# A change to a kernel

A Trainium2 kernel in Tile for eight cores. Each change is traced through the code before it is run; then its result is given, and at the end why.

## The inputs

From the reference program:

~~~python
D_MODEL = 1024
BATCH = 1
SEQ = 256
DEPTH = 2
HEAD_DIM = 64
A_HEADS = 8
A_KV_RANK = 128
IDX_HEADS = 4
IDX_DIM = 64
IDX_TOPK_MAX = 256
B_HEADS = 8
C_HEADS = 16
MOBA_BLOCK = 256
MOBA_TOPK = 3
Q_BLOCK = 128
D_FF = -(-8 * D_MODEL // (3 * 256)) * 256
DEEPNORM_ALPHA = (2 * DEPTH) ** 0.25
DEEPNORM_BETA = (8 * DEPTH) ** -0.25
EVEN_IN = A_HEADS * HEAD_DIM + A_KV_RANK + IDX_HEADS * IDX_DIM + IDX_DIM + IDX_HEADS + 3 * B_HEADS * HEAD_DIM
ODD_IN = 3 * C_HEADS * HEAD_DIM
NEG = -1e30
kernel_name = "hybrid_dsa_stickbreak_moba_deepnorm"
_drawn_inputs = setup_float32
def setup_float32(seed: int = 0) -> dict:
    key = jax.random.key(0)
    ks = jax.random.split(key, 16)
    n_even = (DEPTH + 1) // 2
    n_odd = DEPTH // 2
    f32 = jnp.float32
    nrm = lambda k, shp, s: jax.random.normal(k, shp, f32) * s
    return {
        "x": jax.random.normal(ks[0], (BATCH, SEQ, D_MODEL), f32),
        "even_w_in": nrm(ks[1], (n_even, D_MODEL, EVEN_IN), D_MODEL ** -0.5),
        "even_kv_norm": 1.0 + nrm(ks[2], (n_even, A_KV_RANK), 0.05),
        "even_w_uk": nrm(ks[3], (n_even, A_HEADS, HEAD_DIM, A_KV_RANK), A_KV_RANK ** -0.5),
        "even_w_uv": nrm(ks[4], (n_even, A_HEADS, A_KV_RANK, HEAD_DIM), A_KV_RANK ** -0.5),
        "even_w_out": nrm(ks[5], (n_even, D_MODEL, D_MODEL), D_MODEL ** -0.5 * DEEPNORM_BETA),
        "odd_w_in": nrm(ks[6], (n_odd, D_MODEL, ODD_IN), D_MODEL ** -0.5),
        "odd_w_out": nrm(ks[7], (n_odd, D_MODEL, D_MODEL), D_MODEL ** -0.5 * DEEPNORM_BETA),
        "ln_mix_g": 1.0 + nrm(ks[8], (DEPTH, D_MODEL), 0.05),
        "ln_mix_b": nrm(ks[9], (DEPTH, D_MODEL), 0.02),
        "ffn_gate": nrm(ks[10], (DEPTH, D_MODEL, D_FF), D_MODEL ** -0.5),
        "ffn_up": nrm(ks[11], (DEPTH, D_MODEL, D_FF), D_MODEL ** -0.5),
        "ffn_down": nrm(ks[12], (DEPTH, D_FF, D_MODEL), D_FF ** -0.5 * DEEPNORM_BETA),
        "ln_ffn_g": 1.0 + nrm(ks[13], (DEPTH, D_MODEL), 0.05),
        "ln_ffn_b": nrm(ks[14], (DEPTH, D_MODEL), 0.02),
    }
def setup_float32(seed=0):
    import zlib
    import numpy as np
    out = dict(_drawn_inputs(seed))
    spreads = {}
    factors = {'even_kv_norm': 8.0}
    for name, (base, spread) in spreads.items():
        noise = np.random.default_rng([zlib.crc32(name.encode()), seed]).standard_normal(out[name].shape)
        drawn = base * np.exp(spread * noise) if base else spread * noise
        out[name] = __import__('jax').numpy.asarray(drawn.astype(out[name].dtype))
    for name, factor in factors.items():
        out[name] = (out[name] * factor).astype(out[name].dtype)
    return out
def setup_inputs():
    return {k: jnp.asarray(v).astype(jnp.bfloat16) for k, v in setup_float32(0).items()}
~~~

## The kernel

This version passes the check below.

~~~python
import numpy as np
import ml_dtypes
import concourse.bass as bass
from concourse import mybir
AF = mybir.ActivationFunctionType
ALU = mybir.AluOpType
AX = mybir.AxisListType
BF = mybir.dt.bfloat16
F32 = mybir.dt.float32
NEG = -1e30
SELV = -3e38
ALPHA = 4 ** 0.25
ALL = ("core_a", "core_b", "hbm")
RG = [list(range(8))]
def input_shard_spec():
    return {
        "even_w_uk": (None, ALL, None, None),
        "even_w_uv": (None, ALL, None, None),
        "ffn_gate": (None, None, ALL),
        "ffn_up": (None, None, ALL),
    }
def _consts():
    bf = ml_dtypes.bfloat16
    q = np.arange(128)
    ident = np.eye(128, dtype=np.float32)
    causal = np.where(q[None, :] <= q[:, None], 0.0, NEG)
    strict = np.where(q[None, :] < q[:, None], 0.0, NEG)
    a_hi = np.float32(bf(ALPHA))
    a_lo = np.float32(bf(ALPHA - a_hi))
    shared = np.concatenate(
        [ident, causal, strict, np.full((128, 128), 1.0 / 1024), np.full((128, 128), 1.0 / 128),
         ident * a_hi, ident * a_lo], axis=1).astype(np.float32).astype(bf)
    aug = np.zeros((8, 2, 3 * 128 + 256), np.float32)
    for r in range(8):
        sl = [2.0 ** -(r + 1), 2.0 ** (-(2 * r + 1) / 2), 2.0 ** (-(2 * r + 2) / 2)]
        for i, s in enumerate(sl):
            hi = np.float32(bf(np.float32(s)))
            lo = np.float32(bf(np.float32(s) - hi))
            aug[r, 0, i * 128:(i + 1) * 128] = hi
            aug[r, 1, i * 128:(i + 1) * 128] = lo
        aug[r, :, 384:] = np.arange(256)
    aug = aug.astype(bf)
    cm = np.zeros((8, 32, 384), np.float32)
    cm[:, np.arange(128) % 32, 256 + np.arange(128)] = 1.0
    for r in range(8):
        qq = 16 * r + np.arange(32) % 16 + 128 * (np.arange(32) // 16)
        cm[r, :, 0:256] = np.where(np.arange(256)[None, :] <= qq[:, None], 0.0, NEG)
    lane = np.arange(128)
    d = np.zeros((128, 36), np.float32)
    d[lane, lane % 32] = 1.0
    d[lane, 32 + lane // 32] = 1.0
    return shared, aug, cm, d
def kernel(tc, ins, outs):
    nc = tc.nc
    V, A, G, T = nc.vector, nc.scalar, nc.gpsimd, nc.tensor
    shared_np, aug_np, cm_np, d_np = _consts()
    shared_d = nc.inline_tensor(shared_np, name="k_shared")
    aug_d = nc.inline_tensor(aug_np, name="k_aug")
    cm_d = nc.inline_tensor(cm_np, name="k_cm")
    d_d = nc.inline_tensor(d_np, name="k_delta")
    x, out = ins["x"], outs[0]
    win, wodd = ins["even_w_in"], ins["odd_w_in"]
    with tc.sbuf_pool(name="sb", bufs=1) as P, tc.psum_pool(name="ps", bufs=8) as PP:
        def ps(dt=F32):
            return PP.tile([128, 512 if dt == F32 else 1024], dt, name="psb", tag="ps")
        def sb(shape, dt, name, **kw):
            return P.tile(shape, dt, name=name, **kw)
        pid_s = nc.sync.partition_id()
        pid_a = nc.scalar.partition_id()
        cst = sb([128, 7 * 128], BF, "cst")
        nc.scalar.dma_start(out=cst[:], in_=shared_d[:, :])
        xo = sb([32, 1024], BF, "xo")
        nc.scalar.dma_start(out=xo[:], in_=x[0, bass.ds(pid_a * 32, 32), :])
        xq = sb([32, 1024], BF, "xq")
        for t in range(2):
            nc.scalar.dma_start(out=xq[16 * t:16 * t + 16, :], in_=x[0, bass.ds(pid_a * 16 + 128 * t, 16), :])
        xa = sb([128, 2, 1024], BF, "xa")
        xr = x[0].rearrange("(t p) f -> p t f", p=128)
        nc.sync.dma_start(out=xa[:], in_=xr)
        wi = sb([128, 8, 324], BF, "wi")
        winr = win[0].rearrange("(c p) f -> p c f", p=128)
        nc.sync.dma_start(out=wi[:], in_=winr[:, :, 640:964])
        dd = sb([128, 36], F32, "dd")
        nc.scalar.dma_start(out=dd[:], in_=d_d[:, :])
        cmt = sb([32, 384], F32, "cmt")
        nc.scalar.dma_start(out=cmt[:], in_=cm_d[bass.ds(pid_a, 1)].rearrange("a p f -> (a p) f"))
        aug = sb([2, 640], BF, "aug")
        nc.scalar.dma_start(out=aug[:], in_=aug_d[bass.ds(pid_a, 1)].rearrange("a p f -> (a p) f"))
        rows = sb([65, 128], BF, "rows")
        for i, nm in enumerate(("ln_mix_g", "ln_mix_b", "ln_ffn_g", "ln_ffn_b")):
            nc.scalar.dma_start(out=rows[16 * i:16 * i + 16, :], in_=ins[nm].rearrange("l (c p) -> (l c) p", p=128))
        nc.scalar.dma_start(out=rows[64:65, :], in_=ins["even_kv_norm"][:, :])
        wuk = sb([64, 128], BF, "wuk")
        nc.scalar.dma_start(out=wuk[:], in_=ins["even_w_uk"][0, 0])
        wuv = sb([128, 64], BF, "wuv")
        nc.scalar.dma_start(out=wuv[:], in_=ins["even_w_uv"][0, 0])
        wb = sb([128, 8, 4, 64], BF, "wb")
        for j, off in enumerate((964, 1476, 1988, 0)):
            nc.sync.dma_start(out=wb[:, :, j, :], in_=winr[:, :, bass.ds(pid_s * 64 + off, 64)])
        wc = sb([128, 8, 128], BF, "wc")
        nc.sync.dma_start(out=wc[:], in_=winr[:, :, 512:640])
        def load_wout(src, perm):
            w = sb([128, 8, 1024], BF, "wout", tag="wout")
            if perm:
                nc.sync.dma_start(out=w[0:64], in_=src[0:512, :].rearrange("(c p) f -> p c f", p=64))
                nc.sync.dma_start(out=w[64:128], in_=src[512:1024, :].rearrange("(c p) f -> p c f", p=64))
            else:
                sr = src.rearrange("(c p) f -> p c f", p=128)
                nc.sync.dma_start(out=w[:, 0:4], in_=sr[:, 0:4])
                nc.sync.dma_start(out=w[:, 4:8], in_=sr[:, 4:8])
            return w
        def load_gu(l):
            wg = sb([128, 8, 352], BF, "wg", tag="wg")
            wu = sb([128, 8, 352], BF, "wu", tag="wu")
            nc.sync.dma_start(out=wg[:], in_=ins["ffn_gate"][l].rearrange("(c p) f -> p c f", p=128))
            nc.sync.dma_start(out=wu[:], in_=ins["ffn_up"][l].rearrange("(c p) f -> p c f", p=128))
            return wg, wu
        def load_wd(l):
            w = [P.tile([128, 8, 1024], BF, name="wd%d_%d" % (l, k), tag="wd", bufs=4) for k in range(3)]
            src = ins["ffn_down"][l].rearrange("(r f) n -> f r n", r=8)
            for k in range(3):
                n = 128 if k < 2 else 96
                for g in range(2):
                    nc.sync.dma_start(out=w[k][0:n, 4 * g:4 * g + 4], in_=src[128 * k:128 * k + n, 4 * g:4 * g + 4, :])
            return w
        wout0 = load_wout(ins["even_w_out"][0], True)
        wg0, wu0 = load_gu(0)
        wd0 = load_wd(0)
        wo = sb([128, 8, 3, 128], BF, "wo")
        wor = wodd[0].rearrange("(c p) f -> p c f", p=128)
        for j in range(3):
            nc.sync.dma_start(out=wo[:, :, j, :], in_=wor[:, :, bass.ds(pid_s * 128 + 1024 * j, 128)])
        ident = cst[:, 0:128]
        causal = cst[:, 128:256]
        strict = cst[:, 256:384]
        o1024 = cst[:, 384:512]
        o128 = cst[:, 512:640]
        ahi = cst[:, 640:768]
        alo = cst[:, 768:896]
        neghalf = sb([128, 256], F32, "neghalf")
        G.memset(neghalf[:], -0.5)
        penr = [sb([128, 256], BF, "penr%d" % t) for t in range(2)]
        orv = [sb([128, 8, 32], BF, "orv%d" % l) for l in range(2)]
        hr = [sb([128, 8, 8, 32], BF, "hr%d" % l) for l in range(3)]
        fr = [[sb([128, 8, 32], BF, "fr%d_%d" % (l, k)) for k in range(3)] for l in range(2)]
        outr = sb([128, 8, 256], BF, "outr")
        shared = [t[:] for t in penr] + [t[:] for t in orv] + [t[:] for t in hr] + [t[:] for l in fr for t in l] + [outr[:]]
        with tc.collective(replica_groups=RG, shared_outs=shared, sems=14) as cc:
            sems = list(cc.sems)
            def bcast(dst, src, **kw):
                s = sems.pop(0)
                inc = cc.remote_dma_broadcast_einops(dst, src, remote_sem=s, **kw)
                dd_ = dst.to_physical() if isinstance(dst, bass.MultiPartitionAP) else dst
                cc.wait_inc(s, inc, acquire=[dd_])
            xoT = sb([128, 8, 32], BF, "xoT")
            pt = ps(BF)
            for c in range(8):
                T.transpose(pt[:, 32 * c:32 * c + 32], xo[:, 128 * c:128 * c + 128], ident[0:32, 0:32])
            A.copy(xoT[:].rearrange("p c t -> p (c t)"), pt[:, 0:256])
            xqT = sb([128, 8, 32], BF, "xqT")
            pt = ps(BF)
            for c in range(8):
                T.transpose(pt[:, 32 * c:32 * c + 32], xq[:, 128 * c:128 * c + 128], ident[0:32, 0:32])
            V.tensor_copy(xqT[:].rearrange("p c t -> p (c t)"), pt[:, 0:256])
            xT = sb([128, 8, 256], BF, "xT")
            for g in range(2):
                pt = ps(BF)
                for c in range(4):
                    for t in range(2):
                        T.transpose(pt[:, 256 * c + 128 * t:256 * c + 128 * t + 128],
                                    xa[:, t, 128 * (4 * g + c):128 * (4 * g + c) + 128], ident)
                dst = xT[:, 4 * g:4 * g + 4, :].rearrange("p c t -> p (c t)")
                V.tensor_copy(dst[:, 0:512], pt[:, 0:512])
                A.copy(dst[:, 512:1024], pt[:, 512:1024])
            pq = ps()
            for h in range(4):
                for c in range(8):
                    T.matmul(pq[0:64, 32 * h:32 * h + 32], lhsT=wi[:, c, 64 * h:64 * h + 64], rhs=xqT[:, c, :],
                             start=(c == 0), stop=(c == 7))
            qi = sb([64, 128], F32, "qi")
            V.tensor_copy(qi[:], pq[0:64, 0:128])
            pw = ps()
            for c in range(8):
                T.matmul(pw[0:32, 0:4], lhsT=xqT[:, c, :], rhs=wi[:, c, 320:324], start=(c == 0), stop=(c == 7))
            w4 = sb([32, 4], F32, "w4")
            V.tensor_copy(w4[:], pw[0:32, 0:4])
            T.matmul(pw[:, 8:12], lhsT=cmt[:, 256:384], rhs=w4[:], start=True, stop=True)
            wl4 = sb([128, 4], F32, "wl4")
            wl = sb([128, 1], F32, "wl")
            V.scalar_tensor_tensor(wl4[:], pw[:, 8:12], 1.0, dd[:, 32:36], ALU.mult, ALU.mult, accum_out=wl[:])
            pk = ps()
            for c in range(8):
                T.matmul(pk[0:64, 0:256], lhsT=wi[:, c, 256:320], rhs=xT[:, c, :], start=(c == 0), stop=(c == 7))
            ki = sb([64, 256], F32, "ki")
            V.tensor_copy(ki[:], pk[0:64, 0:256])
            pd = ps()
            T.matmul(pd[:, 0:256], lhsT=qi[:], rhs=ki[:], start=True, stop=True)
            rl = sb([128, 256], F32, "rl")
            V.tensor_scalar(rl[:], pd[:, 0:256], 0.0, wl[:], ALU.max, ALU.mult)
            pi = ps()
            T.matmul(pi[0:32, 0:256], lhsT=dd[:, 0:32], rhs=rl[:], start=True, stop=True)
            work = sb([32, 256], F32, "work")
            V.tensor_tensor(work[:], pi[0:32, 0:256], cmt[:, 0:256], ALU.add)
            m8 = sb([32, 8, 8], F32, "m8")
            for i in range(8):
                V.max(m8[:, i, :], work[:])
                V.match_replace(work[:], m8[:, i, :], work[:], SELV)
            pen = sb([32, 256], BF, "pen")
            V.tensor_scalar(pen[:], work[:], -2e38, NEG, ALU.is_gt, ALU.mult)
            for t in range(2):
                bcast(penr[t][:], pen[16 * t:16 * t + 16, :], repeat="R q k -> S (R q) k")
            pr = ps(BF)
            T.transpose(pr[:, 0:65], rows[:], ident[0:65, 0:65])
            lnv = sb([128, 65], F32, "lnv")
            A.copy(lnv[:], pr[:, 0:65])
            T.transpose(pr[:, 128:192], wuk[:], ident[0:64, 0:64])
            wukT = sb([128, 64], BF, "wukT")
            A.copy(wukT[:], pr[:, 128:192])
            qk2 = sb([128, 256], BF, "qk2")
            kb = sb([64, 256], BF, "kb")
            p1 = ps()
            for c in range(8):
                T.matmul(p1[0:64, 0:256], lhsT=wb[:, c, 0, :], rhs=xT[:, c, :], start=(c == 0), stop=(c == 7))
            qb = sb([64, 256], BF, "qb")
            A.activation(qb[:], p1[0:64, 0:256], AF.Copy, scale=0.125)
            p1 = ps()
            for c in range(8):
                T.matmul(p1[0:64, 0:256], lhsT=wb[:, c, 1, :], rhs=xT[:, c, :], start=(c == 0), stop=(c == 7))
            A.copy(kb[:], p1[0:64, 0:256])
            vb = sb([128, 2, 64], BF, "vb")
            pv = ps()
            for t in range(2):
                for c in range(8):
                    T.matmul(pv[:, 64 * t:64 * t + 64], lhsT=xT[:, c, 128 * t:128 * t + 128], rhs=wb[:, c, 2, :],
                             start=(c == 0), stop=(c == 7))
            A.copy(vb[:].rearrange("p t d -> p (t d)"), pv[:, 0:128])
            ost = sb([128, 256], BF, "ost")
            pT = [sb([128, 3, 128], BF, "pTs%d" % i) for i in range(2)]
            sticks = []
            for t in range(2):
                K = 128 * (t + 1)
                pz = ps()
                T.matmul(pz[:, 0:K], lhsT=qb[:, 128 * t:128 * t + 128], rhs=kb[:, 0:K], start=True, stop=False)
                T.matmul(pz[:, K - 128:K], lhsT=ident, rhs=strict, start=False, stop=True)
                u = sb([128, K], F32, "u%d" % t)
                A.activation(u[:], pz[:, 0:K], AF.Tanh, scale=0.5)
                G.tensor_scalar(u[:], u[:], -0.5, 0.5, ALU.mult, ALU.add)
                sc = sb([128, K + 1], F32, "sc%d" % t)
                G.memset(sc[:, K:K + 1], 1.0)
                V.tensor_tensor_scan(sc[:, 0:K][:, ::-1], u[:, ::-1], neghalf[:, 0:K], 1.0, ALU.mult, ALU.max)
                a = sb([128, K], BF, "a%d" % t)
                G.tensor_tensor(a[:], sc[:, 1:K + 1], sc[:, 0:K], ALU.subtract)
                sticks.append(a)
            def pv_out(ps_list, v_of, dst):
                pass
            pA = ps()
            for t in range(2):
                for j in range(t + 1):
                    T.matmul(pA[:, 128 * (t + j):128 * (t + j) + 128], lhsT=sticks[t][:, 128 * j:128 * j + 128], rhs=ident,
                             start=True, stop=True)
            A.copy(pT[0][:].rearrange("p a b -> p (a b)"), pA[:, 0:384])
            pO = ps()
            T.matmul(pO[64:128, 0:128], lhsT=vb[:, 0, :], rhs=pT[0][:, 0, :], start=True, stop=True)
            T.matmul(pO[64:128, 128:256], lhsT=vb[:, 0, :], rhs=pT[0][:, 1, :], start=True, stop=False)
            T.matmul(pO[64:128, 128:256], lhsT=vb[:, 1, :], rhs=pT[0][:, 2, :], start=False, stop=True)
            A.copy(ost[64:128, :], pO[64:128, 0:256])
            p1 = ps()
            for c in range(8):
                T.matmul(p1[0:64, 0:256], lhsT=wb[:, c, 3, :], rhs=xT[:, c, :], start=(c == 0), stop=(c == 7))
            qa = sb([64, 256], BF, "qa")
            A.activation(qa[:], p1[0:64, 0:256], AF.Copy, scale=0.125)
            pc = ps()
            for c in range(8):
                T.matmul(pc[:, 0:256], lhsT=wc[:, c, :], rhs=xT[:, c, :], start=(c == 0), stop=(c == 7))
            csq = sb([128, 256], BF, "csq")
            A.activation(csq[:], pc[:, 0:256], AF.Square)
            pss = ps()
            T.matmul(pss[:, 0:256], lhsT=o128, rhs=csq[:], start=True, stop=True)
            cv = sb([128, 256], F32, "cv")
            A.activation(cv[:], pss[:, 0:256], AF.Copy, bias=1e-6)
            crs = sb([128, 256], F32, "crs")
            G.tensor_tensor(crs[:], cv[:], neghalf[:], ALU.pow)
            ckv = sb([128, 256], BF, "ckv")
            V.scalar_tensor_tensor(ckv[:], pc[:, 0:256], lnv[:, 64:65], crs[:], ALU.mult, ALU.mult)
            pke = ps()
            T.matmul(pke[0:64, 0:256], lhsT=wukT[:], rhs=ckv[:], start=True, stop=True)
            ke = sb([64, 256], BF, "ke")
            A.copy(ke[:], pke[0:64, 0:256])
            ve = sb([128, 2, 64], BF, "ve")
            for t in range(2):
                T.matmul(pke[:, 256 + 64 * t:320 + 64 * t], lhsT=ckv[:, 128 * t:128 * t + 128], rhs=wuv[:], start=True, stop=True)
            A.copy(ve[:].rearrange("p t d -> p (t d)"), pke[:, 256:384])
            def softmax_head(qT, kT, si, v_of, pT, pO, po0, extra=None, nm=""):
                lo = ps()
                diags, ps_ = [], []
                lgs = []
                for t in range(2):
                    K = 128 * (t + 1)
                    lg = ps()
                    T.matmul(lg[:, 0:K], lhsT=qT[:, 128 * t:128 * t + 128], rhs=kT[:, 0:K], start=True, stop=False)
                    T.matmul(lg[:, 0:K], lhsT=aug[:, 128 * si:128 * si + 128], rhs=aug[:, 384:384 + K], start=False, stop=False)
                    T.matmul(lg[:, K - 128:K], lhsT=ident, rhs=causal, start=False, stop=(extra is None))
                    lgs.append(lg)
                for t in range(2):
                    K = 128 * (t + 1)
                    lg = lgs[t]
                    if extra is not None:
                        T.matmul(lg[:, 0:K], lhsT=ident, rhs=extra[t][:, 0:K], start=False, stop=True)
                    nm_ = sb([128, 4], F32, "nm%s%d" % (nm, t))
                    V.tensor_reduce(nm_[:, 0:1], lg[:, 0:K], AX.X, ALU.max, negate=True)
                    p = sb([128, K], BF, "p%s%d" % (nm, t))
                    A.activation(p[:], lg[:, 0:K], AF.Exp, bias=nm_[:, 0:1], accum_out=nm_[:, 1:2])
                    V.reciprocal(nm_[:, 2:3], nm_[:, 1:2])
                    dg = sb([128, 128], BF, "dg%s%d" % (nm, t))
                    V.tensor_scalar(dg[:], ident, nm_[:, 2:3], None, ALU.mult)
                    for j in range(t + 1):
                        T.matmul(lo[:, 128 * (t + j):128 * (t + j) + 128], lhsT=p[:, 128 * j:128 * j + 128], rhs=dg[:],
                                 start=True, stop=True)
                    if t == 0:
                        A.copy(pT[:, 0, :], lo[:, 0:128])
                        T.matmul(pO[po0:po0 + 64, 0:128], lhsT=v_of(0), rhs=pT[:, 0, :], start=True, stop=True)
                    else:
                        V.tensor_copy(pT[:, 1:3, :].rearrange("p a b -> p (a b)"), lo[:, 128:384])
                        T.matmul(pO[po0:po0 + 64, 128:256], lhsT=v_of(0), rhs=pT[:, 1, :], start=True, stop=False)
                        T.matmul(pO[po0:po0 + 64, 128:256], lhsT=v_of(1), rhs=pT[:, 2, :], start=False, stop=True)
            pO = ps()
            softmax_head(qa, ke, 0, lambda t: ve[:, t, :], pT[1], pO, 0, extra=penr, nm="a")
            A.copy(ost[0:64, :], pO[0:64, 0:256])
            bcast(orv[0][:], ost[:].rearrange("p (s t) -> p s t", s=8), rearrange="R p S t -> S p R t")
            def layer_norm(py, gi, dst, nm):
                yy = sb([128, 8, 2, 32], BF, "yy" + nm)
                pyv = py[:, 0:256].rearrange("p (c t) -> p c t", c=8)
                A.activation(yy[:, :, 1, :], pyv, AF.Square)
                V.tensor_copy(yy[:, :, 0, :], pyv)
                st = ps()
                for c in range(8):
                    T.matmul(st[:, 0:64], lhsT=o1024, rhs=yy[:, c].rearrange("p a t -> p (a t)"), start=(c == 0), stop=(c == 7))
                mu = sb([128, 4, 32], F32, "mu" + nm)
                A.copy(mu[:, 0, :], st[:, 0:32])
                A.activation(mu[:, 1, :], st[:, 0:32], AF.Square)
                V.scalar_tensor_tensor(mu[:, 2, :], st[:, 32:64], 1e-5, mu[:, 1, :], ALU.add, ALU.subtract)
                G.tensor_tensor(mu[:, 3, :], mu[:, 2, :], neghalf[:, 0:32], ALU.pow)
                xm = sb([128, 8, 32], F32, "xm" + nm)
                V.tensor_tensor(xm[:], pyv, mu[:, 0:1, :].broadcast_to([128, 8, 32]), ALU.subtract)
                V.tensor_tensor(xm[:], xm[:], lnv[:, gi:gi + 8].unsqueeze(2).broadcast_to([128, 8, 32]), ALU.mult)
                V.tensor_tensor(xm[:], xm[:], mu[:, 3:4, :].broadcast_to([128, 8, 32]), ALU.mult)
                V.tensor_tensor(dst, xm[:], lnv[:, gi + 16:gi + 24].unsqueeze(2).broadcast_to([128, 8, 32]), ALU.add)
            def residual(py, hT):
                hf = hT.rearrange("p c t -> p (c t)")
                T.matmul(py[:, 0:256], lhsT=ahi, rhs=hf, start=True, stop=False, skip_group_check=True)
                T.matmul(py[:, 0:256], lhsT=alo, rhs=hf, start=False, stop=False, skip_group_check=True)
            def out_proj(hT, o8, w):
                py = ps()
                residual(py, hT)
                for r in range(8):
                    for c in range(8):
                        T.matmul(py[:, 32 * c:32 * c + 32], lhsT=w[:, r, 128 * c:128 * c + 128], rhs=o8[:, r, :],
                                 start=False, stop=(r == 7), skip_group_check=True)
                return py
            def ffn(l, hall, hT, wg, wu, wd):
                py = ps()
                residual(py, hT)
                for k in range(3):
                    n = 128 if k < 2 else 96
                    pg = ps()
                    for (w, o) in ((wg, 0), (wu, 256)):
                        for c in range(8):
                            T.matmul(pg[0:n, o:o + 256], lhsT=w[:, c, 128 * k:128 * k + n], rhs=hall[:, :, c, :],
                                     start=(c == 0), stop=(c == 7))
                    sg = sb([128, 256], F32, "sg%d" % k)
                    A.activation(sg[0:n, :], pg[0:n, 0:256], AF.Silu)
                    hid = sb([128, 8, 32], BF, "hid%d_%d" % (l, k))
                    V.tensor_tensor(hid[0:n].rearrange("p s t -> p (s t)"), pg[0:n, 256:512], sg[0:n, :], ALU.mult)
                    bcast(fr[l][k][0:n], hid[0:n], rearrange="R p S t -> S p R t")
                for k in range(3):
                    n = 128 if k < 2 else 96
                    for r in range(8):
                        for c in range(8):
                            T.matmul(py[:, 32 * c:32 * c + 32], lhsT=wd[k][0:n, r, 128 * c:128 * c + 128], rhs=fr[l][k][0:n, r, :],
                                     start=False, stop=(k == 2 and r == 7), skip_group_check=True)
                return py
            hT = [sb([128, 8, 32], BF, "hT%d" % i) for i in range(4)]
            py = out_proj(xoT[:], orv[0], wout0)
            layer_norm(py, 0, hT[0][:], "0")
            bcast(hr[0][:], hT[0][:], repeat="R p c t -> S p R c t")
            wout1 = load_wout(ins["odd_w_out"][0], False)
            py = ffn(0, hr[0], hT[0][:], wg0, wu0, wd0)
            wg1, wu1 = load_gu(1)
            wd1 = load_wd(1)
            layer_norm(py, 32, hT[1][:], "1")
            bcast(hr[1][:], hT[1][:], repeat="R p c t -> S p R c t")
            qT = sb([128, 256], BF, "qT1")
            kT = sb([128, 256], BF, "kT1")
            v1 = sb([128, 2, 128], BF, "v1")
            pq = ps()
            for c in range(8):
                T.matmul(pq[:, 0:256], lhsT=wo[:, c, 0, :], rhs=hr[1][:, :, c, :], start=(c == 0), stop=(c == 7))
            A.activation(qT[:], pq[:, 0:256], AF.Copy, scale=0.125)
            pk = ps()
            for c in range(8):
                T.matmul(pk[:, 0:256], lhsT=wo[:, c, 1, :], rhs=hr[1][:, :, c, :], start=(c == 0), stop=(c == 7))
            V.tensor_copy(kT[:], pk[:, 0:256])
            pv = ps()
            for c in range(8):
                T.matmul(pv[:, 0:256], lhsT=wo[:, c, 2, :], rhs=hr[1][:, :, c, :], start=(c == 0), stop=(c == 7))
            vT = sb([128, 256], BF, "vT1")
            A.copy(vT[:], pv[:, 0:256])
            pv = ps(BF)
            for t in range(2):
                T.transpose(pv[:, 128 * t:128 * t + 128], vT[:, 128 * t:128 * t + 128], ident)
            A.copy(v1[:].rearrange("p t d -> p (t d)"), pv[:, 0:256])
            ost1 = sb([128, 256], BF, "ost1")
            for h in range(2):
                pO = ps()
                softmax_head(qT[64 * h:64 * h + 64], kT[64 * h:64 * h + 64], 1 + h,
                             lambda t: v1[:, t, 64 * h:64 * h + 64], pT[h], pO, 64 * h, nm="m%d" % h)
                A.copy(ost1[64 * h:64 * h + 64, :], pO[64 * h:64 * h + 64, 0:256])
            bcast(orv[1][:], ost1[:].rearrange("p (s t) -> p s t", s=8), rearrange="R p S t -> S p R t")
            py = out_proj(hT[1][:], orv[1], wout1)
            layer_norm(py, 8, hT[2][:], "2")
            bcast(hr[2][:], hT[2][:], repeat="R p c t -> S p R c t")
            py = ffn(1, hr[2], hT[2][:], wg1, wu1, wd1)
            layer_norm(py, 40, hT[3][:], "3")
            po = ps(BF)
            for c in range(8):
                T.transpose(po[0:32, 128 * c:128 * c + 128], hT[3][:, c, :], ident)
            of = sb([32, 1024], BF, "of")
            A.copy(of[:, 0:512], po[0:32, 0:512])
            V.tensor_copy(of[:, 512:1024], po[0:32, 512:1024])
            bcast(outr[:], of[:], repeat="R p (b f) -> S (b p) R f", sizes={"b": 4})
            ov = out[0].rearrange("(r p) (b f) -> b p r f", p=32, b=4)
            for b in range(4):
                eng = (nc.sync, nc.scalar)[b % 2]
                eng.dma_start(out=ov[b], in_=outr[32 * b:32 * b + 32])
~~~

## The check

Each version is built for the chip and then run in the instruction-level simulator with its race detector on. The run must end, and the outputs must be finite and agree with the reference within bounds. A version can fail by a data race, a semaphore race, a deadlock, NaN or inf, wrong values, a read of memory that it has not written, or a refusal by the build. The simulator fills memory that was never written with NaN and refuses most reads of bytes that still belong to an earlier tile. Tile gives a tile its slot at its first write; tiles of one tag take their slots in the order in which the code first writes them, while other ready work may be reordered; a deadlock over slots is found when the kernel is built.

## Change 1, to the kernel above

~~~diff
--- before.py
+++ after.py
@@ -68,24 +68,25 @@
         pid_s = nc.sync.partition_id()
         pid_a = nc.scalar.partition_id()
         cst = sb([128, 7 * 128], BF, "cst")
-        nc.scalar.dma_start(out=cst[:], in_=shared_d[:, :])
-        xo = sb([32, 1024], BF, "xo")
-        nc.scalar.dma_start(out=xo[:], in_=x[0, bass.ds(pid_a * 32, 32), :])
+        nc.scalar.dma_start(out=cst[:, 0:128], in_=shared_d[:, 0:128])
         xq = sb([32, 1024], BF, "xq")
         for t in range(2):
             nc.scalar.dma_start(out=xq[16 * t:16 * t + 16, :], in_=x[0, bass.ds(pid_a * 16 + 128 * t, 16), :])
+        wi = sb([128, 8, 324], BF, "wi")
+        winr = win[0].rearrange("(c p) f -> p c f", p=128)
         xa = sb([128, 2, 1024], BF, "xa")
         xr = x[0].rearrange("(t p) f -> p t f", p=128)
         nc.sync.dma_start(out=xa[:], in_=xr)
-        wi = sb([128, 8, 324], BF, "wi")
-        winr = win[0].rearrange("(c p) f -> p c f", p=128)
         nc.sync.dma_start(out=wi[:], in_=winr[:, :, 640:964])
         dd = sb([128, 36], F32, "dd")
         nc.scalar.dma_start(out=dd[:], in_=d_d[:, :])
         cmt = sb([32, 384], F32, "cmt")
         nc.scalar.dma_start(out=cmt[:], in_=cm_d[bass.ds(pid_a, 1)].rearrange("a p f -> (a p) f"))
+        nc.scalar.dma_start(out=cst[:, 128:896], in_=shared_d[:, 128:896])
         aug = sb([2, 640], BF, "aug")
         nc.scalar.dma_start(out=aug[:], in_=aug_d[bass.ds(pid_a, 1)].rearrange("a p f -> (a p) f"))
+        xo = sb([32, 1024], BF, "xo")
+        nc.scalar.dma_start(out=xo[:], in_=x[0, bass.ds(pid_a * 32, 32), :])
         rows = sb([65, 128], BF, "rows")
         for i, nm in enumerate(("ln_mix_g", "ln_mix_b", "ln_ffn_g", "ln_ffn_b")):
             nc.scalar.dma_start(out=rows[16 * i:16 * i + 16, :], in_=ins[nm].rearrange("l (c p) -> (l c) p", p=128))
@@ -99,6 +100,11 @@
             nc.sync.dma_start(out=wb[:, :, j, :], in_=winr[:, :, bass.ds(pid_s * 64 + off, 64)])
         wc = sb([128, 8, 128], BF, "wc")
         nc.sync.dma_start(out=wc[:], in_=winr[:, :, 512:640])
+        def gate(d, on):
+            if on is not None:
+                tc.add_manual_dep(d.ins, on.ins.name, mybir.DependencyInfo(mybir.DependencyClass.Sync, mybir.DependencyReason.DATA), reason="gate")
+        def after(a, b):
+            tc.add_manual_dep(a.ins, b.ins.name, mybir.DependencyInfo(mybir.DependencyClass.NoSync, mybir.DependencyReason.DATA), reason="order")
         def load_wout(src, perm):
             w = sb([128, 8, 1024], BF, "wout", tag="wout")
             if perm:
@@ -115,21 +121,22 @@
             nc.sync.dma_start(out=wg[:], in_=ins["ffn_gate"][l].rearrange("(c p) f -> p c f", p=128))
             nc.sync.dma_start(out=wu[:], in_=ins["ffn_up"][l].rearrange("(c p) f -> p c f", p=128))
             return wg, wu
-        def load_wd(l):
-            w = [P.tile([128, 8, 1024], BF, name="wd%d_%d" % (l, k), tag="wd", bufs=4) for k in range(3)]
+        def alloc_wd(l):
+            return [P.tile([128, 8, 1024], BF, name="wd%d_%d" % (l, k), tag="wd", bufs=4) for k in range(3)]
+        def load_wd(w, l, k, r0, r1, on=None):
             src = ins["ffn_down"][l].rearrange("(r f) n -> f r n", r=8)
-            for k in range(3):
-                n = 128 if k < 2 else 96
-                for g in range(2):
-                    nc.sync.dma_start(out=w[k][0:n, 4 * g:4 * g + 4], in_=src[128 * k:128 * k + n, 4 * g:4 * g + 4, :])
-            return w
+            n = 128 if k < 2 else 96
+            gate(nc.sync.dma_start(out=w[k][0:n, r0:r1], in_=src[128 * k:128 * k + n, r0:r1, :]), on)
+        def load_wo(on=None):
+            wo = sb([128, 8, 3, 128], BF, "wo")
+            wor = wodd[0].rearrange("(c p) f -> p c f", p=128)
+            for j in range(3):
+                gate(nc.sync.dma_start(out=wo[:, :, j, :], in_=wor[:, :, bass.ds(pid_s * 128 + 1024 * j, 128)]), on)
+            return wo
         wout0 = load_wout(ins["even_w_out"][0], True)
         wg0, wu0 = load_gu(0)
-        wd0 = load_wd(0)
-        wo = sb([128, 8, 3, 128], BF, "wo")
-        wor = wodd[0].rearrange("(c p) f -> p c f", p=128)
-        for j in range(3):
-            nc.sync.dma_start(out=wo[:, :, j, :], in_=wor[:, :, bass.ds(pid_s * 128 + 1024 * j, 128)])
+        wd0 = alloc_wd(0)
+        load_wd(wd0, 0, 0, 0, 4)
         ident = cst[:, 0:128]
         causal = cst[:, 128:256]
         strict = cst[:, 256:384]
@@ -137,6 +144,8 @@
         o128 = cst[:, 512:640]
         ahi = cst[:, 640:768]
         alo = cst[:, 768:896]
+        eps6 = sb([128, 1], F32, "eps6")
+        G.memset(eps6[:], 1e-6)
         neghalf = sb([128, 256], F32, "neghalf")
         G.memset(neghalf[:], -0.5)
         penr = [sb([128, 256], BF, "penr%d" % t) for t in range(2)]
@@ -277,9 +286,9 @@
             pss = ps()
             T.matmul(pss[:, 0:256], lhsT=o128, rhs=csq[:], start=True, stop=True)
             cv = sb([128, 256], F32, "cv")
-            A.activation(cv[:], pss[:, 0:256], AF.Copy, bias=1e-6)
+            A.activation(cv[:], pss[:, 0:256], AF.Sqrt, bias=eps6[:])
             crs = sb([128, 256], F32, "crs")
-            G.tensor_tensor(crs[:], cv[:], neghalf[:], ALU.pow)
+            V.reciprocal(crs[:], cv[:])
             ckv = sb([128, 256], BF, "ckv")
             V.scalar_tensor_tensor(ckv[:], pc[:, 0:256], lnv[:, 64:65], crs[:], ALU.mult, ALU.mult)
             pke = ps()
@@ -307,7 +316,7 @@
                     if extra is not None:
                         T.matmul(lg[:, 0:K], lhsT=ident, rhs=extra[t][:, 0:K], start=False, stop=True)
                     nm_ = sb([128, 4], F32, "nm%s%d" % (nm, t))
-                    V.tensor_reduce(nm_[:, 0:1], lg[:, 0:K], AX.X, ALU.max, negate=True)
+                    mx = V.tensor_reduce(nm_[:, 0:1], lg[:, 0:K], AX.X, ALU.max, negate=True)
                     p = sb([128, K], BF, "p%s%d" % (nm, t))
                     A.activation(p[:], lg[:, 0:K], AF.Exp, bias=nm_[:, 0:1], accum_out=nm_[:, 1:2])
                     V.reciprocal(nm_[:, 2:3], nm_[:, 1:2])
@@ -323,28 +332,33 @@
                         V.tensor_copy(pT[:, 1:3, :].rearrange("p a b -> p (a b)"), lo[:, 128:384])
                         T.matmul(pO[po0:po0 + 64, 128:256], lhsT=v_of(0), rhs=pT[:, 1, :], start=True, stop=False)
                         T.matmul(pO[po0:po0 + 64, 128:256], lhsT=v_of(1), rhs=pT[:, 2, :], start=False, stop=True)
+                return mx
             pO = ps()
-            softmax_head(qa, ke, 0, lambda t: ve[:, t, :], pT[1], pO, 0, extra=penr, nm="a")
+            mx = softmax_head(qa, ke, 0, lambda t: ve[:, t, :], pT[1], pO, 0, extra=penr, nm="a")
             A.copy(ost[0:64, :], pO[0:64, 0:256])
             bcast(orv[0][:], ost[:].rearrange("p (s t) -> p s t", s=8), rearrange="R p S t -> S p R t")
             def layer_norm(py, gi, dst, nm):
-                yy = sb([128, 8, 2, 32], BF, "yy" + nm)
+                y1 = sb([128, 8, 32], BF, "y1" + nm)
+                y2 = sb([128, 8, 32], BF, "y2" + nm)
                 pyv = py[:, 0:256].rearrange("p (c t) -> p c t", c=8)
-                A.activation(yy[:, :, 1, :], pyv, AF.Square)
-                V.tensor_copy(yy[:, :, 0, :], pyv)
+                sq_i = A.activation(y2[:], pyv, AF.Square)
+                V.tensor_copy(y1[:], pyv)
                 st = ps()
                 for c in range(8):
-                    T.matmul(st[:, 0:64], lhsT=o1024, rhs=yy[:, c].rearrange("p a t -> p (a t)"), start=(c == 0), stop=(c == 7))
-                mu = sb([128, 4, 32], F32, "mu" + nm)
+                    T.matmul(st[:, 0:32], lhsT=o1024, rhs=y1[:, c, :], start=(c == 0), stop=(c == 7))
+                for c in range(8):
+                    T.matmul(st[:, 32:64], lhsT=o1024, rhs=y2[:, c, :], start=(c == 0), stop=(c == 7))
+                mu = sb([128, 5, 32], F32, "mu" + nm)
                 A.copy(mu[:, 0, :], st[:, 0:32])
                 A.activation(mu[:, 1, :], st[:, 0:32], AF.Square)
                 V.scalar_tensor_tensor(mu[:, 2, :], st[:, 32:64], 1e-5, mu[:, 1, :], ALU.add, ALU.subtract)
-                G.tensor_tensor(mu[:, 3, :], mu[:, 2, :], neghalf[:, 0:32], ALU.pow)
+                A.activation(mu[:, 4, :], mu[:, 2, :], AF.Sqrt)
+                V.reciprocal(mu[:, 3, :], mu[:, 4, :])
                 xm = sb([128, 8, 32], F32, "xm" + nm)
                 V.tensor_tensor(xm[:], pyv, mu[:, 0:1, :].broadcast_to([128, 8, 32]), ALU.subtract)
                 V.tensor_tensor(xm[:], xm[:], lnv[:, gi:gi + 8].unsqueeze(2).broadcast_to([128, 8, 32]), ALU.mult)
                 V.tensor_tensor(xm[:], xm[:], mu[:, 3:4, :].broadcast_to([128, 8, 32]), ALU.mult)
-                V.tensor_tensor(dst, xm[:], lnv[:, gi + 16:gi + 24].unsqueeze(2).broadcast_to([128, 8, 32]), ALU.add)
+                return sq_i, V.tensor_tensor(dst, xm[:], lnv[:, gi + 16:gi + 24].unsqueeze(2).broadcast_to([128, 8, 32]), ALU.add)
             def residual(py, hT):
                 hf = hT.rearrange("p c t -> p (c t)")
                 T.matmul(py[:, 0:256], lhsT=ahi, rhs=hf, start=True, stop=False, skip_group_check=True)
@@ -357,7 +371,7 @@
                         T.matmul(py[:, 32 * c:32 * c + 32], lhsT=w[:, r, 128 * c:128 * c + 128], rhs=o8[:, r, :],
                                  start=False, stop=(r == 7), skip_group_check=True)
                 return py
-            def ffn(l, hall, hT, wg, wu, wd):
+            def ffn(l, hall, hT, wg, wu, wd, hook=lambda k, i: None):
                 py = ps()
                 residual(py, hT)
                 for k in range(3):
@@ -365,8 +379,10 @@
                     pg = ps()
                     for (w, o) in ((wg, 0), (wu, 256)):
                         for c in range(8):
-                            T.matmul(pg[0:n, o:o + 256], lhsT=w[:, c, 128 * k:128 * k + n], rhs=hall[:, :, c, :],
+                            mm = T.matmul(pg[0:n, o:o + 256], lhsT=w[:, c, 128 * k:128 * k + n], rhs=hall[:, :, c, :],
                                      start=(c == 0), stop=(c == 7))
+                            if c == 0 and o == 0:
+                                hook(k, mm)
                     sg = sb([128, 256], F32, "sg%d" % k)
                     A.activation(sg[0:n, :], pg[0:n, 0:256], AF.Silu)
                     hid = sb([128, 8, 32], BF, "hid%d_%d" % (l, k))
@@ -380,15 +396,33 @@
                                      start=False, stop=(k == 2 and r == 7), skip_group_check=True)
                 return py
             hT = [sb([128, 8, 32], BF, "hT%d" % i) for i in range(4)]
+            load_wd(wd0, 0, 0, 4, 8, mx)
             py = out_proj(xoT[:], orv[0], wout0)
-            layer_norm(py, 0, hT[0][:], "0")
+            sq_i, h_i = layer_norm(py, 0, hT[0][:], "0")
+            load_wd(wd0, 0, 1, 0, 2, sq_i)
             bcast(hr[0][:], hT[0][:], repeat="R p c t -> S p R c t")
+            A.preload_act_table(AF.Silu)
+            wos = []
+            def hook0(k, i):
+                if k == 0:
+                    load_wd(wd0, 0, 1, 2, 8, i)
+                    load_wd(wd0, 0, 2, 0, 4, i)
+                elif k == 1:
+                    load_wd(wd0, 0, 2, 4, 8, i)
+                else:
+                    wos.append(load_wo(i))
+            py = ffn(0, hr[0], hT[0][:], wg0, wu0, wd0, hook0)
+            wo = wos[0]
+            A.preload_act_table(AF.Sqrt)
+            sq_i, h_i = layer_norm(py, 32, hT[1][:], "1")
+            A.preload_act_table(AF.Exp)
+            bcast(hr[1][:], hT[1][:], repeat="R p c t -> S p R c t")
             wout1 = load_wout(ins["odd_w_out"][0], False)
-            py = ffn(0, hr[0], hT[0][:], wg0, wu0, wd0)
             wg1, wu1 = load_gu(1)
-            wd1 = load_wd(1)
-            layer_norm(py, 32, hT[1][:], "1")
-            bcast(hr[1][:], hT[1][:], repeat="R p c t -> S p R c t")
+            wd1 = alloc_wd(1)
+            for k in range(3):
+                load_wd(wd1, 1, k, 0, 4)
+                load_wd(wd1, 1, k, 4, 8)
             qT = sb([128, 256], BF, "qT1")
             kT = sb([128, 256], BF, "kT1")
             v1 = sb([128, 2, 128], BF, "v1")
~~~

### Trace

1. Hunks in diff order.
 - Load order: `cst` is loaded in two pieces, columns 0:128 and 128:896. `xo` moves behind `aug`, and the `wi` allocation moves ahead of `xa`.
 - Helpers: `gate` and `after` call `tc.add_manual_dep`.
 - `load_wd` is split into `alloc_wd` plus piecewise loads, and `load_wo` becomes a function. At the top only `wd0[0][:, 0:4]` is loaded.
 - New tile `eps6` [128,1].
 - KV norm: `AF.Sqrt` plus `V.reciprocal` replace the `pow`.
 - `softmax_head` returns `mx`.
 - `layer_norm`: `yy` becomes `y1` and `y2`; one matmul chain becomes two in bank `st`; `mu` grows to 5 rows; `pow` becomes Sqrt plus reciprocal.
 - `ffn` takes `hook`.
 - Main flow: gated loads of `wd0` and `wo`, table preloads, and the `wout1` load moved behind `ffn(0)` and the `hr[1]` broadcast.

2. `cst` pieces: 0+128 and 128+768 give all 896 columns. The first reader is `ident` (0:128); `strict`, `o128`, `causal`, `o1024`, `ahi` and `alo` lie in the second piece, which is traced before any of them is read. Tile orders each read behind the DMA that writes its bytes. `xo` is still loaded before the `xo` transposes are traced. `wi` is allocated, then written whole by the same 640:964 load (324 columns).

3. Is `wd0` fully written before the down projection reads it?
 - k=0: rows r 0:4 at the top, then 4:8 gated on `mx`.
 - k=1: 0:2 gated on `sq_i`, then 2:8 in `hook0(0)`.
 - k=2: 0:4 in `hook0(0)`, then 4:8 in `hook0(1)`.
 Every tile has r = 0..7. `n` is 128, 128, 96, and the reads use `wd[k][0:n, r, ...]` with the same n. The hooks run inside the first `for k in range(3)` of `ffn`; the reads are in the second loop, traced later. Every byte read has an earlier traced writer.

4. Hook trips: `hook(k, mm)` fires only when `c == 0 and o == 0`, once per k. k=0 issues two loads, k=1 one, k=2 appends `wo`. After `ffn`, `wos` holds exactly one item, so `wo = wos[0]` is bound before the `wo[:, c, 0, :]` matmuls. `ffn(1, ...)` passes no hook and takes the empty lambda; its `wd1` comes from the six ungated loads that cover k = 0..2, r 0:4 and 4:8.

5. Do the gates form a cycle? In `gate`, the later DMA is the first argument and the earlier instruction's name the second. The `issue_after` description uses the same sense, an edge to the earlier instruction from the later one. So the DMA waits for `mx`, `sq_i` or `mm`.
 - `mx` is the t=1 max in head "a"; it needs no `wd0`.
 - `sq_i` needs `py` from `out_proj`, which needs `wout0` and `orv[0]`.
 - Each `mm` needs `wg0` and `hr[0]`; these precede all down-projection matmuls.
 None depends on the DMA it gates, so every edge points backward in the trace.

6. Slots of tag "wd", 4 buffers. First writes in code order: `wd0_0` (slot 1), `wd0_1` (2), `wd0_2` (3), `wd1_0` (4), then `wd1_1` and `wd1_2`, which need `wd0_0` and `wd0_1` released. Their release follows the `ffn(0)` down matmuls, which wait on nothing from `wd1`. Tags "wout", "wg" and "wu" have one buffer each: `wout1` waits for `out_proj` 0, `wg1` for the gate matmuls of `ffn(0)`.
 Could a sync-queue load stuck on such a release stand ahead of a `wd0` load that the release needs? `wout0` and `wg0` are released without any `wd0` read. `wd1_1` needs `wd0_0` read; the down loop starts by reading `wd0_0`, and the `wd0` first writes precede `wd1_1` by tag order. The remaining piece `wd0_2[4:8]` is not needed for `wd0_0`'s release; for `wd1_2` the release of `wd0_1` likewise comes before any k=2 read. No circle remains.

7. `layer_norm` in PSUM. The first chain writes `st[:, 0:32]` over c = 0..7 and ends; the second starts on `st[:, 32:64]`. Its start clears `has_written` bits of the bank. The Trainium skill's PSUM page says that clears bits, not data, and harms only a group still open; group one is closed, so the means stay.
 Could ACT read `st[:, 0:32]` while PE writes 32:64 of that bank? Both chains are traced before `A.copy(mu[:, 0, :], st[:, 0:32])`, and Tile serializes same-bank accesses by different engines. `y1` holds the values and `y2` the squares, so columns 0:32 are the mean and 32:64 the mean square, as the later lines use them.

8. Numbers: `mu[:, 2]` = mean square + 1e-5 − mean². Row 4 is its root, row 3 the reciprocal, which equals the old power −0.5. Row 4 is written by ACT before DVE reads it. In the KV norm, sqrt(mean + 1e-6) then reciprocal equals the old result. Both arguments are positive for this data. The skill's sqrt error of tens of ULP in fp32 is far below bf16 rounding.

9. Operands: `eps6` is [128,1] fp32 in SBUF, written by the GpSimd memset before its ACT read. `V.reciprocal` works SBUF to SBUF. `V.scalar_tensor_tensor` with `pc` has one PSUM tensor. `neghalf` is still written and read by the scan. GpSimd gains no PSUM operand.

10. Table preloads: they touch no tile in the printed lines. The ScalarE page warns that a function missing from the active set gives wrong data without a fault, but a compiler pass puts a load before each activation that needs one. The body of `preload_act_table` is not printed.

11. Space: `y1`+`y2` equal the 1024 bytes of `yy`; `mu` adds 128 bytes four times and `eps6` at most 32, about 544 in all. A sum of the tiles stands near 196,400 bytes of about 212,992, so more than 16 KB remains. PSUM tiles are allocated in the same order as before.

12. Semaphores: 2 for `penr`, 2 for `orv`, 3 for `hr`, 6 for `fr`, 1 for `outr` make 14, matching `sems=14`. Moving the `bcast(hr[1])` line relative to loads leaves the pop order unchanged.

13. Weighing: no fault is found. The riskiest new access is the late, gated piece `wd0_2[4:8]` read by the k=2, r=4..7 matmuls; its load in `hook0(1)` is traced before the down loop, so Tile makes the matmul wait. What remains open is how the builder treats the manual edges and preloads. The forecast is a pass.

Verdict before the run: it passes the check (chance of passing: 84 in 100).

### Result

The version passed the check.

## Why change 1 passed

A near version read memory that it had not written, or went out of bounds:

~~~text
concourse.bass_interp.WorkerFailure: Worker process crashed during simulation: 1 (exit code 1), 2 (exit code 1), 3 (exit code 1), 5 (exit code 1), 6 (exit code 1), 7 (exit code 1), 8 (exit code 1)
Worker 1 raised RuntimeError: Attempt to read data for sbuf tensor wd0_1_147 (id: 23) accessed memory that's uninitialized
(The other workers' errors are in this exception's `raised`, and on stderr.)
~~~

From that version to this one:

~~~diff
--- before.py
+++ after.py
@@ -372,8 +372,7 @@
                                  start=False, stop=(r == 7), skip_group_check=True)
                 return py
-            def ffn(l, hall, hT, wg, wu, wd):
+            def ffn(l, hall, hT, wg, wu, wd, hook=lambda k, i: None):
                 py = ps()
                 residual(py, hT)
-                gi_ = []
                 for k in range(3):
                     n = 128 if k < 2 else 96
@@ -384,5 +383,5 @@
                                      start=(c == 0), stop=(c == 7))
                             if c == 0 and o == 0:
-                                gi_.append(mm)
+                                hook(k, mm)
                     sg = sb([128, 256], F32, "sg%d" % k)
                     A.activation(sg[0:n, :], pg[0:n, 0:256], AF.Silu)
@@ -396,5 +395,5 @@
                             T.matmul(py[:, 32 * c:32 * c + 32], lhsT=wd[k][0:n, r, 128 * c:128 * c + 128], rhs=fr[l][k][0:n, r, :],
                                      start=False, stop=(k == 2 and r == 7), skip_group_check=True)
-                return py, gi_
+                return py
             hT = [sb([128, 8, 32], BF, "hT%d" % i) for i in range(4)]
             load_wd(wd0, 0, 0, 4, 8, mx)
@@ -404,9 +403,15 @@
             bcast(hr[0][:], hT[0][:], repeat="R p c t -> S p R c t")
             A.preload_act_table(AF.Silu)
-            py, g_i = ffn(0, hr[0], hT[0][:], wg0, wu0, wd0)
-            load_wd(wd0, 0, 1, 2, 8, g_i[0])
-            load_wd(wd0, 0, 2, 0, 4, g_i[0])
-            load_wd(wd0, 0, 2, 4, 8, g_i[1])
-            wo = load_wo(g_i[2])
+            wos = []
+            def hook0(k, i):
+                if k == 0:
+                    load_wd(wd0, 0, 1, 2, 8, i)
+                    load_wd(wd0, 0, 2, 0, 4, i)
+                elif k == 1:
+                    load_wd(wd0, 0, 2, 4, 8, i)
+                else:
+                    wos.append(load_wo(i))
+            py = ffn(0, hr[0], hT[0][:], wg0, wu0, wd0, hook0)
+            wo = wos[0]
             A.preload_act_table(AF.Sqrt)
             sq_i, h_i = layer_norm(py, 32, hT[1][:], "1")
@@ -449,5 +454,5 @@
             layer_norm(py, 8, hT[2][:], "2")
             bcast(hr[2][:], hT[2][:], repeat="R p c t -> S p R c t")
-            py, _ = ffn(1, hr[2], hT[2][:], wg1, wu1, wd1)
+            py = ffn(1, hr[2], hT[2][:], wg1, wu1, wd1)
             layer_norm(py, 40, hT[3][:], "3")
             po = ps(BF)
~~~

The change is most exposed at the late pieces of `wd0`. At the top of the kernel only `load_wd(wd0, 0, 0, 0, 4)` remains, so every other piece must be traced before the down loop reads `wd[k][0:n, r, ...]`. In this version `hook(k, mm)` runs inside the first `for k in range(3)` of `ffn`. `hook0` therefore issues rows 2:8 of `wd0[1]` and rows 0:4 and 4:8 of `wd0[2]` before the second loop is traced. Each read then has an earlier writer, and Tile makes it wait.

The near version collected `gi_`, returned it, and called `load_wd(wd0, 0, 1, 2, 8, g_i[0])` only after `ffn`. Its down matmuls were traced when `wd0[1]` held rows 0:2 alone, from `load_wd(wd0, 0, 1, 0, 2, sq_i)`. A load traced after a read is no source for that read. The message names `wd0_1` as uninitialized. The first such read is likely k=1, r=2, since `wd0[0]` was complete by then. The deciding rule is Tile's tracking of dependences in traced order, confirmed by the message. The gates close no cycle: `mx`, `sq_i` and each `mm` need none of the pieces they gate.

On a chip. No chip run of this version is shown, and a pass in the simulator leaves that open.

The trace in hindsight. The forecast was right. Step 3 decided it: rows 0..7 of all three `wd0` tiles have a writer traced ahead of the second loop. Step 4 supports it with one hook call per k. Recounted: the pieces 4+4, 2+6 and 4+4 each give 8 rows; the semaphores 2+2+3+6+1 give 14; the growth 4 × 128 + 32 gives 544 bytes; the tile sum comes to about 196,480 bytes, consistent with "near 196,400". Step 10 rested on the unprinted body of `preload_act_table`, and step 5 inferred the argument order of `add_manual_dep`. The pass settles in the simulator that the preloads and manual edges build and run without deadlock.

To carry over. When a weight load is split and gated on an instruction inside the function that also consumes the weights, check that every piece is issued in traced order before its first read, not after the function returns. Then check that the gating instruction does not itself need the gated piece.
